# A change to a kernel

A Trainium2 kernel in raw Bass. Each change is traced through the code before it is run; then its result is given, and at the end why.

## The inputs

From the reference program:

~~~python
D_MODEL = 1024
BATCH = 1
SEQ = 512
DEPTH = 2
N_META = 16
GRID_W = 64
EPS = 1e-6
MLA_HEADS = D_MODEL // 128
MLA_NOPE = 64
MLA_ROPE = 32
MLA_V = 64
MLA_Q_RANK = D_MODEL // 4
MLA_KV_RANK = D_MODEL // 8
ROPE_THETA = 10000.0
Q_BLOCK = 128
NAT_HEADS = D_MODEL // 128
NAT_DIM = 64
WIN_ROWS = 8
WIN_COLS = 16
HY_WIDTH = D_MODEL // 2
HY_ORDER = 2
HY_SHORT = 3
HY_BANDS = 16
HY_EMB = 1 + 2 * HY_BANDS
HY_FFN = 64
HY_DIRS = 2
HY_TARGET = 1e-2
HY_MIN_RATE = math.log(1.0 / HY_TARGET) / 1.5
HY_MAX_RATE = math.log(1.0 / HY_TARGET) / 0.3
CF_WIDTH = D_MODEL // 2
CF_KERNEL = 31
MOE_GROUPS = 4
MOE_EXPERTS = 8
MOE_TOPK = 2
MOE_HIDDEN = D_MODEL // 4
A_IN_SIZES = (MLA_Q_RANK, MLA_KV_RANK, MLA_ROPE, NAT_HEADS * NAT_DIM, NAT_HEADS * NAT_DIM, NAT_HEADS * NAT_DIM)
A_OUT_WIDTH = MLA_HEADS * MLA_V + NAT_HEADS * NAT_DIM
C_IN_WIDTH = (HY_ORDER + 1) * HY_WIDTH + 2 * CF_WIDTH
C_OUT_WIDTH = HY_WIDTH + CF_WIDTH
~~~

The reference program's inputs, by name, type and shape:

~~~text
x: float32 [1, 512, 1024]
meta_tokens: float32 [16, 1024]
norm_mix: float32 [2, 1024]
norm_ffn: float32 [2, 1024]
norm_final: float32 [1024]
a_w_in: float32 [1, 1024, 1952]
mla_q_norm: float32 [1, 256]
mla_w_uq: float32 [1, 256, 768]
mla_kv_norm: float32 [1, 128]
mla_w_ukv: float32 [1, 128, 1024]
nat_rpb: float32 [1, 8, 15, 31]
a_w_out: float32 [1, 1024, 1024]
c_w_in: float32 [1, 1024, 2560]
hy_short_w: float32 [1, 3, 1536]
hy_short_b: float32 [1, 1536]
hy_ffn_w1: float32 [1, 33, 64]
hy_ffn_b1: float32 [1, 64]
hy_ffn_w2: float32 [1, 64, 64]
hy_ffn_b2: float32 [1, 64]
hy_ffn_w3: float32 [1, 64, 2048]
hy_sin_freq: float32 [1, 64]
hy_log_decay: float32 [1, 2, 2, 512]
hy_bias: float32 [1, 2, 512]
cf_dw_w: float32 [1, 31, 512]
cf_dw_b: float32 [1, 512]
cf_ln_g: float32 [1, 512]
cf_ln_b: float32 [1, 512]
c_w_out: float32 [1, 1024, 1024]
moe_w_group: float32 [2, 1024, 4]
moe_b_group: float32 [2, 4]
moe_w_router: float32 [2, 4, 1024, 8]
moe_b_router: float32 [2, 4, 8]
moe_w1: float32 [2, 4, 8, 1024, 256]
moe_w3: float32 [2, 4, 8, 1024, 256]
moe_w2: float32 [2, 4, 8, 256, 1024]
~~~

## The kernel

This version passes the check below. Parts that the changes do not touch are left out, as marked.

~~~python
import math
from contextlib import ExitStack
import numpy as np
import concourse.bass as bass
from concourse import mybir
F32 = mybir.dt.float32
I32 = mybir.dt.int32
ALU = mybir.AluOpType
ACT = mybir.ActivationFunctionType
AX = mybir.AxisListType
P = 128
D = 1024
KC = D // P
META = 16
SEQ = 512
T = META + SEQ
HT = T // 2
NT = 5
EPS = 1e-6
HEADS = 8
NOPE, ROPE, VD = 64, 32, 64
QK = NOPE + ROPE
QR, KVR = 256, 128
WIN_ROWS, WIN_COLS, GRID_W = 8, 16, 64
GROUPS, EXPERTS, HID = 4, 8, 256
NE = GROUPS * EXPERTS
NL = GROUPS + NE
# ... lines 28 to 30 left out
NX = (2 * T - 1) // CAP
SLOTS = (NE + NX) * CAP
HYW = 512
HYC = HYW // P
# ... lines 35 to 39 left out
FC = 5
FL = T // 2 + 1
FT = 3
# ... lines 43 to 46 left out
def rows_of(t):
    return P if t < 4 else META
# ... lines 49 to 52 left out
def time_cols(t):
    return slice(META + P * t, META + P * t + P) if t < 4 else slice(0, META)
def tile_cols(t):
    return slice(P * t, P * t + rows_of(t))
class Chain:
    def __init__(self, sem):
        self.sem, self.n = sem, 0
    def link(self, eng, ins):
        self.n += 1
        ins.then_inc(self.sem, 1)
        eng.wait_ge(self.sem, self.n)
def build(nc, A):
# ... lines 65 to 72 left out
    def clear(*sems):
        for s in sems:
# ... lines 75 to 79 left out
    with top:
        sb = scope_alloc(top)
        ps = top.enter_context(nc.psum_tensor("ps", [P, 8, 512], F32))
# ... lines 83 to 94 left out
        s_router = sem("router_loaded")
        router_loads = ((router_b, "router_b"), (later, "later"), (valid, "valid"), (first, "first"),
                        (expert_tab, "expert_tab"))
        dve_chain, act_chain = Chain(sem("dve_chain")), Chain(sem("act_chain"))
# ... lines 99 to 106 left out
        def load_gain(sp, gbc, gain):
            sp.dma_start(gbc[:, :], gain).then_inc(s_gain, 16)
# ... lines 109 to 114 left out
        with nc.Block() as block:
            @block.sync
            def _(sp):
                for t in range(NT):
                    sp.dma_start(h[0:rows_of(t), t, :], A["x"][0, P * t:P * t + P, :] if t < 4 else A["meta_tokens"]).then_inc(s_in[t], 16)
                load_gain(sp, gain0, A["norm_mix0"])
                sp.dma_start(ident[:, :], A["ident"]).then_inc(s_ident, 16)
                for dst, name in router_loads:
                    src = A[name]
                    sp.dma_start(dst[:, :] if len(src.shape) == 2 else dst[:, :, :], src).then_inc(s_router, 16)
# ... lines 125 to 135 left out
                dve.wait_ge(s_one, 2)
        def clear_slots(eng):
            rows = [xs[n:n + P, :] for n in range(0, SLOTS, P)] + [ys[n:n + P, :] for n in range(NE * CAP, SLOTS, P)]
# ... lines 139 to 145 stand in the diff
                al = scope_alloc(scope)
                ms, rt, rs = (al(f"{tag}_{n}", [P, NT]) for n in ("ms", "rt", "rs"))
                with nc.Block() as block:
                    @block.sync
                    def _(sp):
                        for dst, src, done in also:
                            sp.dma_start(dst, src).then_inc(done, 16)
                        if store is not None:
                            s_out = sem("output_stored")
                            for t in range(tiles):
                                sp.wait_ge(s_xn, t + 1)
                                sp.dma_start(store[0, P * t:P * t + P, :], xn[:, t, :]).then_inc(s_out, 16)
                            sp.wait_ge(s_out, 16 * tiles)
                    @block.scalar
                    def _(act):
                        act.wait_ge(s_ms, 1)
                        act.activation(rt[:, :], ms[:, :], ACT.Sqrt).then_inc(s_rt, 1)
                        if yT is not None:
                            for t in range(NT):
                                act.wait_ge(s_tp, 2 * t + 1)
                                act.copy(yT[:, 0:4, time_cols(t)],
                                         ps[:, (2 * t) % 8, :].rearrange("p (c n) -> p c n", c=4)[:, :, 0:rows_of(t)]
                                         ).then_inc(s_ea, 1)
                    @block.vector
                    def _(dve):
                        dve.wait_ge(s_squares, tiles)
                        dve.tensor_scalar(ms[:, :], ssq[:, :], 1.0 / D, EPS, ALU.mult, ALU.add).then_inc(s_ms, 1)
# ... lines 173 to 189 stand in the diff
                        if yT is None:
                            return
                        for t in range(NT):
                            r = rows_of(t)
                            pe.wait_ge(s_xn, t + 1)
                            xc = xn[0:r, t, :].rearrange("p (q c) -> p c q", c=KC)
                            for half in range(2):
                                if t == 4:
                                    pe.wait_ge(s_ed if half else s_ea, 1)
                                bank = (2 * t + half) % 8
# ... lines 200 to 205 stand in the diff
                sp.dma_start(wo[:, k, :], w[k * P:(k + 1) * P, :]).then_inc(s_wo, 16)
        def out_phase(tag, chunk, wo, s_wo, cols, tiles, prefetch, scratch):
            s_job, s_add = sem_again("out_product"), sem_again("out_added")
            with nc.Block() as block:
# ... lines 210 to 213 left out
                def _(pe):
                    pe.wait_ge(s_wo, 16 * KC)
                    for j in range(2 * tiles):
# ... lines 217 to 219 left out
                        for k in range(KC):
                            last = pe.matmul(ps[0:rows_of(t), j % 8, :], chunk(k)[:, cols(t)], wo[:, k, n * 512:(n + 1) * 512],
                                             start=k == 0, stop=k == KC - 1)
                        last.then_inc(s_job, 1)
                @block.vector
                def _(dve):
                    for j in range(2 * tiles):
                        t, n = divmod(j, 2)
                        r = rows_of(t)
# ... lines 229 to 231 left out
                    dve.wait_ge(s_add, 2 * tiles)
# ... lines 233 to 242 left out
        def expert_weights(L, ring_scope):
# ... lines 244 to 246 left out
            def ral(name, shape):
                return ring_scope.enter_context(nc.sbuf_tensor(f"m{L}_{name}", shape, F32, side="right"))
            w1, w3, w2 = ral("w1", [P, RING, KC, HID]), ral("w3", [P, RING, KC, HID]), ral("w2", [P, RING, 2, D])
# ... lines 250 to 256 left out
            gbc, scratch = ral("gain", [P, D]), ral("squares", [P, D])
            def prefetch(sp):
                load_gain(sp, gbc, A[f"norm_ffn{L}"])
# ... lines 260 to 262 left out
            return w1, w3, w2, s_w13, s_w2, load_w13, load_w2, gbc, scratch, prefetch
        def moe_phase(L, weights, ring_scope, tiles, ahead, gain):
            tag = f"m{L}_"
            def sems(*names):
                return [sem_again("moe_" + n) for n in names]
            with ExitStack() as moe:
                al = scope_alloc(moe)
                gate = al(tag + "gate", [P, 2, NT])
                posi = al(tag + "posi", [P, 2, NT], I32)
                xe = al(tag + "extra", [1, NX + 1], I32)
                with ExitStack() as scope:
                    al = scope_alloc(scope)
# ... lines 275 to 289 stand in the diff
            m4, oh4, g4, ohv = (al(tag + n, [P, NT, 4]) for n in ("m4", "oh4", "g4", "oh4_valid"))
            el, e2, eq = al(tag + "el", [P, NT, 8]), al(tag + "e2", [P, NT, 8]), al(tag + "eq", [P, NT, 8])
# ... lines 292 to 297 left out
            nt, ntb, cnt = al(tag + "nt", [NE, 1]), al(tag + "ntb", [NE, P]), al(tag + "count", [NE, 1])
            bcol, bend, ind, ind2 = al(tag + "bcol", [NE, 1]), al(tag + "bend", [NE, 1]), al(tag + "ind", [NE, NX]), al(tag + "ind2", [NE, NX])
            s_lg, s_ga, s_ex, s_M, s_cum, s_nt, s_base, s_ind, s_xe = sems(
                "logits", "differences", "exps", "choices", "ranks", "tiles", "bases", "extras", "extra_experts")
# ... lines 302 to 306 left out
            row = lambda ap, n: ap.unsqueeze(1).to_broadcast([P, NT, n])
            NB = (T - 1) // CAP
# ... lines 309 to 320 stand in the diff
                            pe.matmul(ps[:, 5, t * NE:(t + 1) * NE], ones[:, :], M[:, k, :], start=k == 0, stop=False)
                        pe.matmul(ps[:, 5, t * NE:(t + 1) * NE], later[:, :], M[:, t, :], start=t == 0, stop=True)
# ... lines 323 to 338 left out
                def _(dve):
                    def do(ins):
                        dve_chain.link(dve, ins)
# ... lines 342 to 345 left out
                    def both(*ins):
                        for i in ins:
                            i.then_inc(dve_chain.sem, 1)
                        dve_chain.n += len(ins)
                        dve.wait_ge(dve_chain.sem, dve_chain.n)
# ... lines 351 to 359 stand in the diff
                    tt(oh4[:, :, :], G, wide(col(GM), 4), ALU.is_equal)
                    tt(oh4[:, :, :], oh4[:, :, :], row(first[:, 0:4], 4), ALU.mult)
# ... lines 362 to 365 left out
                    both(dve.tensor_tensor(by_group(M[:, :, :]), by_group(Lg[:, :, GROUPS:NL]), each(oh4[:, :, :]), ALU.mult),
# ... lines 367 to 381 left out
                    both(*(dve.tensor_tensor(by_group(OH[:, k, :, :]), oh[:, k, :, :].unsqueeze(2).to_broadcast([P, NT, GROUPS, EXPERTS]),
# ... lines 383 to 421 left out
        def scatter_phase(tag, xn, posi, tiles):
            s_sc = sem(tag + "rows_scattered")
            with nc.Block() as block:
                @block.gpsimd
                def _(pool):
                    for t in range(tiles):
                        for k in range(2):
                            r = rows_of(t)
                            pool.indirect_dma_start(xs[:, :], bass.IndirectOffsetOnAxis(posi[0:r, k, t:t + 1], 0),
                                                    xn[0:r, t, :], None).then_inc(s_sc, 16)
                    pool.wait_ge(s_sc, 2 * tiles * 16)
        def expert_phase(tag, sems, weights, xe):
            w1, w3, w2, s_w13, s_w2, load_w13, load_w2 = weights[0:7]
            with ExitStack() as scope:
# ... lines 436 to 441 left out
                s_x = sems(*(f"x_{r}" for r in range(RING)))
                s_yo = sems("y_out_0", "y_out_1")
                s_tx, s_txc, s_ab, s_sg, s_hd, s_th, s_thc, s_y, s_yd = sems(
                    "x_turned", "xT_copied", "hidden_products", "silu_done", "hidden_ready", "hidden_turned", "hT_copied",
                    "y_product", "y_copied")
                s_ew, s_ex, s_eo = sems("extra_weights", "extra_x", "extra_y_out")
                s_turning, = sems("turning")
# ... lines 449 to 491 left out
                def silu(act, e, bank):
                    act.wait_ge(s_ab, e + 1)
                    act.activation(sg[UP, :], ps[C, bank, 0:HID], ACT.Silu).then_inc(s_sg, 1)
# ... lines 495 to 498 left out
                def hide(dve, e, bank):
                    dve.wait_ge(s_sg, e + 1)
                    dve.tensor_tensor(hd[:, :], sg[UP, :], ps[UP, bank, 0:HID], ALU.mult).then_inc(s_hd, 1)
# ... lines 502 to 673 left out
        with ExitStack() as last:
          al = scope_alloc(last)
          mT = al("mT", [P, KC, T])
          with ExitStack() as attn:
# ... lines 678 to 684 left out
            with ExitStack() as scope:
                al = scope_alloc(scope)
                yT = al("yT_a", [P, KC, T])
                R = 4
                s_w = [sem_again(f"projection_w{j}_loaded") for j in range(R)]
                wr = al("a1_w", [P, R, KC, P])
                with ExitStack() as s2:
                    xn = scope_alloc(s2)("xn_a", [P, NT, D])
# ... lines 693 to 700 left out
                s_wnv, s_job, s_ea, s_ed = sem("a1_wnv_loaded"), sem("a1_product"), sem("a1_act_copied"), sem("a1_dve_copied")
# ... lines 702 to 879 left out
            with ExitStack() as scope:
# ... lines 881 to 894 left out
                MLA_SCALE, NAT_SCALE = QK ** -0.5, NOPE ** -0.5
# ... lines 896 to 907 left out
                with nc.Block() as block:
# ... lines 909 to 916 left out
                    def _(pe):
                        for n in range(STEPS + PVLAG + NT):
# ... lines 919 to 935 left out
                            if m >= 0 and m % (2 * NT) == NT and m // NT < NH:
# ... lines 937 to 942 left out
                                for k in range(2):
                                    for kc in range(NT):
                                        for i in range(2):
                                            at = (g + i) % HEADS * VD
# ... lines 947 to 963 left out
                    def _(dve):
                        for n in range(STEPS + LAG):
                            if n < STEPS:
# ... lines 967 to 973 left out
                                if g >= HEADS and t == 0:
                                    dve.wait_ge(s_bias, HEADS)
                                    dve.wait_ge(s_tr, NT * (g - 1))
                                    if g < HEADS + 2:
                                        dve.memset(Pb[0:META, g % 2, 4, META:T], 0.0).then_inc(s_cl, 1)
# ... lines 979 to 983 left out
                                else:
                                    row = prob(n)
                                    if t < 4:
                                        bias = tb[:, g - HEADS, :, :].rearrange("p a b -> p (a b)")
                                        at = (6 - 2 * t) * GRID_W
                                        dve.scalar_tensor_tensor(
                                            out=row[:, META:T], in0=ps[0:r, 2 * s, :], scalar=NAT_SCALE,
                                            in1=bias[:, at:at + SEQ], op0=ALU.mult, op1=ALU.add).then_inc(dve_chain.sem, 1)
# ... lines 992 to 1008 left out
                    def _(act):
                        for n in range(STEPS + PVLAG + NT):
                            if NT * HEADS <= n - LAG < STEPS:
                                copy_turned(act, act.copy, n - LAG)
                            if n < STEPS:
# ... lines 1014 to 1018 left out
                                if g < HEADS:
                                    if t == 0 and g >= 2:
                                        act.wait_ge(s_tr, NT * (g - 1))
                                    act.activation(halves(prob(n)), pair(n % 2, slice(0, r)), ACT.Exp, bias=ng[0:r, b:b + 1],
                                                   scale=MLA_SCALE, accum_out=sm[0:r, b:b + 1]).then_inc(s_ex, 1)
# ... lines 1024 to 1044 left out
          weights = expert_weights(0, ring)
# ... lines 1046 to 1048 left out
        with ExitStack() as conv:
# ... lines 1050 to 1055 left out
            dft = al("dft", [P, 2, FT, FC * P])
            idft = al("idft", [P, 2 * FC, FL])
# ... lines 1058 to 1061 left out
            ntc = al("neg_time", [P, 2, FT])
            ck = al("ck", [P, FC])
# ... lines 1064 to 1067 left out
            with ExitStack() as scope:
                al = scope_alloc(scope)
                yT = al("yT_c", [P, KC, T])
                R = 6
                s_w = [sem_again(f"projection_w{j}_loaded") for j in range(R)]
                wr = al("c1_w", [P, R, KC, P])
                with ExitStack() as s2:
                    xn = scope_alloc(s2)("xn_c", [P, NT, D])
                    norm_phase("nrm2", gain, xn, yT, also=[(wr[:, j, :, :], A["wc"][j], s_w[j]) for j in range(R)])
                ahead.close()
# ... lines 1078 to 1084 stand in the diff
                cw = al("cf_w", [P, HYC, CFK])
                cb = al("cf_b", [P, HYC])
                s_dw = sem("c1_depthwise")
# ... lines 1088 to 1092 left out
                small = [(feat[:, :], "feat"), (w1[:, :], "hy_ffn_w1"), (w2[:, :], "hy_ffn_w2"), (vec[:, :], "hy_vec"),
                         (w3[0:HY_FFN, :, :], "hy_ffn_w3"), (eld[:, :, :], "log_decay"), (ntc[:, :, :], "neg_time"),
                         (ck[:, :], "ck"), (hb[:, :, :], "hy_bias")]
# ... lines 1096 to 1103 left out
                s_taps, s_pad, s_job, s_ea, s_ed, s_cv = (sem(f"c1_{n}") for n in (
                    "taps_loaded", "pads_set", "product", "act_copied", "gated", "short_done"))
                with nc.Block() as block:
                    @block.sync
                    def _(sp):
                        sp.dma_start(sw[:, :, :], A["short_w"]).then_inc(s_taps, 16)
                        sp.dma_start(sbias[:, :], A["short_b"]).then_inc(s_taps, 16)
                        sp.dma_start(cw[:, :, :], A["cf_w"]).then_inc(s_taps, 16)
                        sp.dma_start(cb[:, :], A["cf_b"]).then_inc(s_taps, 16)
                        for j in range(NJ):
                            if j >= R:
                                sp.wait_ge(s_job, j - R + 1)
                                sp.dma_start(wr[:, j % R, :, :], A["wc"][j]).then_inc(s_w[j % R], 16)
                            if j == 0:
                                for dst, name in small:
                                    sp.dma_start(dst, A[name]).then_inc(s_ld, 16)
                        sp.dma_start(dft[:, :, :, :], A["dft"]).then_inc(s_tables, 16)
                        sp.dma_start(idft[:, :, :], A["idft"]).then_inc(s_tables, 16)
                    @block.tensor
                    def _(pe):
                        for j in range(NJ):
# ... lines 1125 to 1131 stand in the diff
                                pe.wait_ge(s_ld, LD)
                                for n in range(2):
                                    last = pe.matmul(ps[HF, 6 + n, 0:FL], w1[:, :], feat[:, n * FL:(n + 1) * FL],
# ... lines 1135 to 1138 left out
                            elif j == 6:
                                pe.wait_ge(s_sin, 1)
                                pe.wait_ge(s_ed, 2)
# ... lines 1142 to 1147 left out
                            for n in range(2):
                                for c in range(KC):
                                    last = pe.matmul(ps[:, 2 * s + n, 0:HT], wr[:, j % R, c, :],
                                                     yT[:, c, n * HT:(n + 1) * HT], start=c == 0, stop=c == KC - 1)
                            last.then_inc(s_job, 1)
# ... lines 1153 to 1158 stand in the diff
                                act.activation(hid[HF, :, :], arg[:, :, :], ACT.Sin).then_inc(s_sin, 1)
                            if i == 3:
                                act.wait_ge(s_ld, LD)
# ... lines 1162 to 1164 left out
                            if i >= 2:
                                act.wait_ge(s_ed, i - 1)
                            act.activation(halves(sg[:, i % 2, :]), pair((2 * i) % 4), ACT.Sigmoid).then_inc(s_ea, 1)
                        for j in range(NHY):
                            act.wait_ge(s_job, NG + j + 1)
# ... lines 1170 to 1175 stand in the diff
                        def depthwise(count):
                            nonlocal taps
                            for n in range(taps, min(taps + count, CFK * HYC)):
# ... lines 1179 to 1183 left out
                                else:
                                    dve.wait_ge(s_dw, n - 1)
                                    ins = dve.scalar_tensor_tensor(out=cc[:, c, :], in0=x, scalar=cw[:, c, k:k + 1],
# ... lines 1187 to 1189 left out
                        def affine(k):
# ... lines 1191 to 1193 left out
                            dve_chain.link(dve, dve.tensor_scalar(arg[:, :, :], ps[HF, 6:8, 0:FL], vec[:, k:k + 1], vec[:, 2:3],
                                                                  ALU.add, ALU.mult))
                            dve_chain.link(dve, dve.tensor_scalar(kk[:, :, :], arg[:, :, :], 1.0 / (2 * math.pi), MAGIC, ALU.mult, ALU.add))
                            dve_chain.link(dve, dve.tensor_scalar(kk[:, :, :], kk[:, :, :], MAGIC, None, ALU.subtract))
                            for part in TURN:
                                dve_chain.link(dve, dve.scalar_tensor_tensor(out=arg[:, :, :], in0=kk[:, :, :], scalar=-part, in1=arg[:, :, :],
                                                                             op0=ALU.mult, op1=ALU.add))
                            dve.tensor_scalar(arg[:, :, :], arg[:, :, :], PI_IN, -PI_IN, ALU.min, ALU.max).then_inc(s_arg, 1)
                        dve_chain.link(dve, dve.memset(glu[:, :, :], 0.0))
                        dve_chain.link(dve, dve.memset(w3[HY_FFN:P, :, :], 0.0))
                        dve_chain.link(dve, dve.memset(hid[HY_FFN:P, :, :], 0.0))
                        dve.memset(xp[:, :, :], 0.0).then_inc(s_pad, 1)
                        dve.wait_ge(s_taps, 64)
                        dve.wait_ge(s_ld, LD)
                        affine(0)
                        for i in range(HYC):
                            dve.wait_ge(s_ea, i + 1)
                            dve.wait_ge(s_job, 2 * i + 2)
                            dve.tensor_tensor(halves(glu[:, i, PAD31:PAD31 + T]), pair((2 * i + 1) % 4), halves(sg[:, i % 2, :]),
                                              ALU.mult).then_inc(s_ed, 1)
                            dve.wait_ge(s_ed, i + 1)
                            if i == 1:
                                depthwise(20)
                            if i == 2:
# ... lines 1218 to 1232 stand in the diff
                            if j < NHY - 1:
                                depthwise(8)
                        depthwise(CFK * HYC)
                        dve.wait_ge(s_dw, CFK * HYC)
            with ExitStack() as scope:
                al = scope_alloc(scope)
                CD = al("CD", [P, 2 * FC, HYW])
                FS = al("FS", [P, 4 * FT, HYW])
                product = al("product", [P, 2 * FC, HYW])
                zt = al("zt", [P, 2, FT, HYW])
# ... lines 1243 to 1245 left out
                s_f, s_dec, s_fe, s_fs = (sem(f"c2_{n}") for n in ("filter_product", "decay", "filter_decayed", "filter_ready"))
                s_tp, s_zt, s_sp, s_se, s_ab, s_cx, s_iv, s_z = (sem(f"c2_{n}") for n in (
                    "z_turned", "z_copied", "spectrum", "spectrum_copied", "z_spectrum", "product_ready", "inverse", "z_ready"))
                s_zero, s_uv = sem("c2_padding_zero"), sem("c2_filter_sums")
                with nc.Block() as block:
                    def filters(pe, o, t):
                        n, r = FT * o + t, fold_rows(t)
                        if n:
                            pe.wait_ge(s_fe, n)
                        if o:
                            pe.wait_ge(s_cx, FC)
# ... lines 1257 to 1261 left out
                    def turn_z(pe, o):
                        pe.wait_ge(s_zf, HYC * (o + 1))
                        for i in range(2 * FT):
                            t, g = divmod(i, 2)
                            r = fold_rows(t)
                            if i >= 2:
                                pe.wait_ge(s_zt, 2 * FT * o + i - 1)
                            if o:
                                pe.wait_ge(s_z, HYC)
# ... lines 1271 to 1280 stand in the diff
                                pe.wait_ge(s_se, 2 * FC * o + i - 1)
# ... lines 1282 to 1299 stand in the diff
                                pe.wait_ge(s_cx, FC * o + m - 1)
                            for g in range(2):
                                for t in range(FT):
                                    last = pe.matmul(ps[0:r, 2 * (m % 2) + g, :], dft[:, g, t, m * P:m * P + r], zt[:, g, t, :],
# ... lines 1304 to 1315 stand in the diff
                    @block.tensor
                    def _(pe):
                        filters(pe, 0, 0)
                        turn_z(pe, 0)
                        for t in range(1, FT):
# ... lines 1321 to 1325 left out
                        for c in range(HYC):
                            if c < FT:
# ... lines 1328 to 1334 left out
                    def decays(act, o):
                        for t in range(FT):
                            r = fold_rows(t)
                            if FT * o + t >= 1:
                                act.wait_ge(s_fe, FT * o + t)
                            for v in range(2):
                                act.activation(dec[0:r, v, :, :], eld[0:r, o::2, :], ACT.Exp,
                                               scale=ntc[0:r, v, t:t + 1]).then_inc(s_dec, 1)
                    def copy_zt(act, o):
                        for i in range(2 * FT):
                            t, g = divmod(i, 2)
                            r = fold_rows(t)
                            act.wait_ge(s_tp, 2 * FT * o + i + 1)
                            if t == FT - 1:
                                act.wait_ge(s_zero, 1)
                            act.copy(zt[0:r, g, t, :], ps[0:r, 4 + g, :]).then_inc(s_zt, 1)
                    def scale_spectrum(act, o):
# ... lines 1352 to 1358 stand in the diff
                        for v in range(2):
                            act.activation(dec[0:r, v, :, :], eld[0:r, 0::2, :], ACT.Exp,
                                           scale=ntc[0:r, v, 0:1]).then_inc(s_dec, 1)
                        copy_zt(act, 0)
                        for t in range(1, FT):
                            r = fold_rows(t)
                            act.wait_ge(s_fe, t)
                            for v in range(2):
                                act.activation(dec[0:r, v, :, :], eld[0:r, 0::2, :], ACT.Exp,
                                               scale=ntc[0:r, v, t:t + 1]).then_inc(s_dec, 1)
                        scale_spectrum(act, 0)
                        decays(act, 1)
                        act.wait_ge(s_cx, FC)
# ... lines 1372 to 1374 left out
                    def _(pool):
                        pool.memset(zt[:, :, FT - 1, :], 0.0).then_inc(s_zero, 1)
                        pool.memset(product[:, 2 * (FC - 1):2 * FC, :], 0.0).then_inc(s_zero, 1)
                        for n in range(2 * FT):
                            r, t = fold_rows(n % FT), n % FT
                            if n == FT:
                                pool.wait_ge(s_sp, 2 * FC)
                            pool.wait_ge(s_uv, 2 * n + 2)
                            pool.tensor_tensor(FS[0:r, 4 * t:4 * t + 2, :], uv[0:r, 0, :, :], uv[0:r, 1, :, :], ALU.add).then_inc(s_fs, 1)
                    def fold_filters(dve, o, t):
# ... lines 1385 to 1391 left out
                        if o:
                            dve.wait_ge(s_cx, FC)
                            if t:
                                dve.wait_ge(s_z, t)
                        fil = tm[:, :, :].rearrange("p (v d) c -> p v d c", v=2)
                        dve.tensor_tensor(tm[0:r, :, :], ps[0:r, 0:4, :], dec[0:r, :, :, :].rearrange("p v d c -> p (v d) c"),
                                          ALU.mult).then_inc(s_fe, 1)
                        dve.wait_ge(s_fe, n + 1)
# ... lines 1400 to 1407 left out
                    def multiply_spectra(dve, o):
                        dve.wait_ge(s_uv, 2 * FT * (o + 1))
                        dve.wait_ge(s_zero, 2)
                        if o:
                            dve.wait_ge(s_z, HYC)
                        for m in range(FC):
                            bank = 2 * (m % 2)
                            r = spectrum_rows(m)
                            dve.wait_ge(s_ab, FC * o + m + 1)
                            dve.wait_ge(s_se, 2 * FC * o + 2 * m + 2)
                            if FC * o + m:
                                dve.wait_ge(s_cx, FC * o + m)
# ... lines 1420 to 1424 left out
                            for k, (at, odd) in enumerate(rows):
                                dve_chain.link(dve, dve.tensor_tensor(product[at, 2 * m + odd, :], tm[at, 0, :], tm[at, 1, :], ALU.subtract))
                                op = dve.tensor_tensor(product[at, 2 * m + 1 - odd, :], tm[at, 2, :], tm[at, 3, :], ALU.add)
                                if k == len(rows) - 1:
                                    op.then_inc(s_cx, 1)
                                else:
                                    dve_chain.link(dve, op)
                    def unfold(dve, o, c):
                        dve.wait_ge(s_iv, HYC * o + c + 1)
                        dve.wait_ge(s_cx, FC * (o + 1))
                        if not o:
                            dve.wait_ge(s_uv, 2 * (FT + min(c + 1, FT)))
                        if HYC * o + c:
                            dve.wait_ge(s_z, HYC * o + c)
                        bank = 4 + 2 * (c % 2)
                        t1 = tm[:, 2 * (c % 2):2 * (c % 2) + 2, :].rearrange("p a b -> p (a b)")[:, 0:T]
                        parts = ((slice(0, FL), slice(0, FL), ALU.add), (slice(FL, T), slice(FL - 2, 0, -1), ALU.subtract))
                        for at, mirror, op in parts:
                            ins = dve.scalar_tensor_tensor(out=t1[:, at], in0=hy[:, c, at], scalar=hb[:, o, c:c + 1],
                                                           in1=ps[:, bank, mirror], op0=ALU.mult, op1=ALU.add)
                        dve_chain.link(dve, ins)
                        for at, mirror, op in parts:
                            ins = dve.tensor_tensor(t1[:, at], t1[:, at], ps[:, bank + 1, mirror], op)
                        dve_chain.link(dve, ins)
                        dve.tensor_tensor(hy[:, c, :], t1, gates[:, HYC * o + c, :], ALU.mult).then_inc(s_z, 1)
                    @block.vector
                    def _(dve):
# ... lines 1452 to 1455 left out
                        for c in range(HYC):
# ... lines 1457 to 1459 left out
                            dve.wait_ge(s_z, c + 1)
# ... lines 1461 to 1465 left out
            with ExitStack() as scope:
# ... lines 1467 to 1475 left out
                weights = expert_weights(1, ring)
                JOBS = 2 * (NT - 1)
                with nc.Block() as block:
                    @block.sync
                    def _(sp):
                        for k in range(KC):
                            sp.dma_start(wo[:, k, :], A["c_w_out"][k * P:(k + 1) * P, :]).then_inc(s_wz if k < HYC else s_wc, 16)
                        sp.dma_start(lg[:, :, :], A["ln_gb"]).then_inc(s_ld, 16)
# ... lines 1484 to 1532 left out
                    def _(act):
# ... lines 1534 to 1536 left out
                        for c in range(HYC):
                            act.wait_ge(s_xc, c + 1)
                            act.activation(cc[:, c, :], cc[:, c, :], ACT.Silu, bias=lg[:, 1, c:c + 1],
                                           scale=lg[:, 0, c:c + 1]).then_inc(s_out, 1)
# ... lines 1541 to 1547 left out
        with ahead:
            xn = scope_alloc(ahead)("xn_out", [P, NT, D])
            norm_phase("nrm4", gain, xn, None, NT - 1, store=A["out"])
def tables():
# ... lines 1552 to 1573 left out
    count = np.where(n == T // 2, 0.5, 1.0)
    dft = np.zeros((FT * P, 2, FC * P))
# ... lines 1576 to 1661 left out
~~~

## The check

Each version is built for the chip and then run in the instruction-level simulator with its race detector on. The run must end, and the outputs must be finite and agree with the reference within bounds. A version can fail by a data race, a semaphore race, a deadlock, NaN or inf, wrong values, a read of memory that it has not written, or a refusal by the build. The simulator fills memory that was never written with NaN and refuses most reads of bytes that still belong to an earlier tile.

## Change 1, to the kernel above

~~~diff
--- before.py
+++ after.py
@@ -139,7 +139,8 @@
             for r in rows:
                 eng.dma_start(r, A["zeros"]).then_inc(s_clear, 16)
             eng.wait_ge(s_clear, 16 * len(rows))
-        def norm_phase(tag, gbc, xn, yT, tiles=NT, also=(), store=None):
+        LOGIT_BANK = 2
+        def norm_phase(tag, gbc, xn, yT, tiles=NT, also=(), store=None, router=None):
             s_ms, s_rt, s_xn = (sem_again(f"norm_{n}") for n in ("mean_ready", "root_ready", "xn_ready"))
             s_tp, s_ea, s_ed = sem_again("norm_turned"), sem_again("norm_act_copied"), sem_again("norm_dve_copied")
             with ExitStack() as scope:
@@ -173,17 +174,19 @@
                         dve.wait_ge(s_rt, 1)
                         dve_chain.link(dve, dve.reciprocal(rs[:, :], rt[:, :]))
                         dve.wait_ge(s_gain, 16)
-                        for t in range(NT if yT is not None else tiles):
-                            r = rows_of(t)
-                            dve.scalar_tensor_tensor(out=xn[0:r, t, :], in0=h[0:r, t, :], scalar=rs[0:r, t:t + 1],
-                                                     in1=gbc[0:r, :], op0=ALU.mult, op1=ALU.mult).then_inc(s_xn, 1)
-                        if yT is not None:
-                            for t in range(NT):
+                        count = NT if yT is not None else tiles
+                        for i in range(count + 1):
+                            if i < count:
+                                r = rows_of(i)
+                                dve.scalar_tensor_tensor(out=xn[0:r, i, :], in0=h[0:r, i, :], scalar=rs[0:r, i:i + 1],
+                                                         in1=gbc[0:r, :], op0=ALU.mult, op1=ALU.mult).then_inc(s_xn, 1)
+                            if i and yT is not None:
+                                t = i - 1
                                 dve.wait_ge(s_tp, 2 * t + 2)
                                 dve.tensor_copy(yT[:, 4:8, time_cols(t)],
                                                 ps[:, (2 * t + 1) % 8, :].rearrange("p (c n) -> p c n", c=4)[:, :, 0:rows_of(t)]
                                                 ).then_inc(s_ed, 1)
-                        else:
+                        if yT is None:
                             dve.wait_ge(s_xn, tiles)
                     @block.tensor
                     def _(pe):
@@ -200,6 +203,16 @@
                                 for c in range(4):
                                     last = pe.transpose(ps[:, bank, c * P:c * P + r], xc[:, 4 * half + c, :], ident[0:r, 0:r])
                                 last.then_inc(s_tp, 1)
+                        if router is not None:
+                            wr, s_loaded, count, s_lg = router
+                            pe.wait_ge(s_loaded, count)
+                            for t in range(NT):
+                                pe.wait_ge(s_ea, max(t, 1) + 1)
+                                pe.wait_ge(s_ed, t + 1)
+                                for c in range(KC):
+                                    last = pe.matmul(ps[0:rows_of(t), LOGIT_BANK, t * NL:(t + 1) * NL], yT[:, c, time_cols(t)], wr[:, c, :],
+                                                     start=c == 0, stop=c == KC - 1)
+                            last.then_inc(s_lg, 1)
             clear(s_gain, s_squares, s_ms, s_rt, s_xn, s_tp, s_ea, s_ed)
         def load_out_weights(sp, wo, w, s_wo):
             for k in range(KC):
@@ -275,15 +288,17 @@
                     xn = al(tag + "xn", [P, NT, D])
                     yT = al(tag + "yT", [P, KC, T])
                     wr = al(tag + "router_w", [P, KC, NL])
-                    norm_phase(f"nrm{2 * L + 1}", weights[-3], xn, yT, tiles, ((wr[:, :, :], A[f"router_w{L}"], s_router),))
-                    route_phase(L, tag, sems, al, yT, wr, gate, posi, xe)
+                    s_lg, = sems("logits")
+                    norm_phase(f"nrm{2 * L + 1}", weights[-3], xn, yT, tiles, ((wr[:, :, :], A[f"router_w{L}"], s_router),),
+                               router=(wr, s_router, 16 * (len(router_loads) + L + 1), s_lg))
+                    route_phase(L, tag, sems, al, gate, posi, xe)
                     scatter_phase(tag, xn, posi, tiles)
                 expert_phase(tag, sems, weights, xe)
                 ring_scope.close()
                 gbc = on_right(ahead, tag + "next_gain", [P, D])
                 combine_phase(tag, sems, gate, posi, tiles, gbc, gain)
                 return gbc
-        def route_phase(L, tag, sems, al, yT, wr, gate, posi, xe):
+        def route_phase(L, tag, sems, al, gate, posi, xe):
             br, val = router_b[:, L, :], valid[:, L, :]
             xrow = expert_tab[:, NE + 1:NE + 1 + NX]
             Lg = al(tag + "logits", [P, NT, NL])
@@ -309,12 +324,6 @@
             with nc.Block() as block:
                 @block.tensor
                 def _(pe):
-                    pe.wait_ge(s_router, 16 * (len(router_loads) + L + 1))
-                    for t in range(NT):
-                        for c in range(KC):
-                            last = pe.matmul(ps[0:rows_of(t), t, 0:NL], yT[:, c, time_cols(t)], wr[:, c, :],
-                                             start=c == 0, stop=c == KC - 1)
-                    last.then_inc(s_lg, 1)
                     pe.wait_ge(s_M, 1)
                     for t in range(NT):
                         for k in range(t):
@@ -351,9 +360,10 @@
                     do(dve.memset(Lg[:, NT - 1, :], 0.0))
                     dve.wait_ge(s_router, 16 * (len(router_loads) + L + 1))
                     dve.wait_ge(s_lg, 1)
-                    both(dve.tensor_tensor(Lg[:, 0:NT - 1, :], ps[:, 0:NT - 1, 0:NL],
+                    logits = ps[:, LOGIT_BANK, 0:NT * NL].rearrange("p (t n) -> p t n", t=NT)
+                    both(dve.tensor_tensor(Lg[:, 0:NT - 1, :], logits[:, 0:NT - 1, :],
                                            br.unsqueeze(1).to_broadcast([P, NT - 1, NL]), ALU.add),
-                         dve.tensor_tensor(Lg[0:META, NT - 1, :], ps[0:META, NT - 1, 0:NL], br[0:META, :], ALU.add))
+                         dve.tensor_tensor(Lg[0:META, NT - 1, :], logits[0:META, NT - 1, :], br[0:META, :], ALU.add))
                     G = Lg[:, :, 0:4]
                     reduce(col(GM), G, ALU.max)
                     dve.tensor_tensor(m4[:, :, :], G, wide(col(GM), 4), ALU.subtract).then_inc(s_ga, 1)
@@ -1078,7 +1088,7 @@
                 NJ, NG, NHY = 20, 8, 12
                 xp = al("c1_padded", [P, 2, T + 2])
                 glu = al("glu", [P, HYC, T + 2 * PAD31])
-                tap = al("c1_tap", [P, T])
+                tap = al("c1_tap", [P, 2, T])
                 sg = al("c1_sigmoid", [P, 2, T])
                 sw = al("short_w", [P, NHY, 3])
                 sbias = al("short_b", [P, NHY])
@@ -1125,7 +1135,7 @@
                             s = j % 4
                             if j >= 4:
                                 if j - 4 >= NG:
-                                    pe.wait_ge(s_ea, HYC + j - 4 - NG + 1)
+                                    pe.wait_ge(s_ea, HYC + 2 * (j - 4 - NG) + 1)
                                 else:
                                     pe.wait_ge(s_ed if j % 2 else s_ea, (j - 4) // 2 + 1)
                             if j == 1:
@@ -1153,6 +1163,7 @@
                     @block.scalar
                     def _(act):
                         act.wait_ge(s_pad, 1)
+                        act.wait_ge(s_taps, 64)
                         for i in range(HYC):
                             if i in (1, 3):
                                 act.wait_ge(s_arg, (i + 1) // 2)
@@ -1170,6 +1181,9 @@
                             if j >= 2:
                                 act.wait_ge(s_cv, j - 1)
                             act.copy(halves(xp[:, j % 2, 1:T + 1]), pair((NG + j) % 4)).then_inc(s_ea, 1)
+                            act.wait_ge(s_ea, HYC + 2 * j + 1)
+                            act.activation(tap[:, j % 2, :], xp[:, j % 2, 0:T], ACT.Identity, bias=sbias[:, j:j + 1],
+                                           scale=sw[:, j, 0:1]).then_inc(s_ea, 1)
                     @block.vector
                     def _(dve):
                         taps = 0
@@ -1218,15 +1232,12 @@
                                 affine(1)
                                 depthwise(20)
                         for j in range(NHY):
-                            x = xp[:, j % 2, :]
-                            dve.wait_ge(s_ea, HYC + j + 1)
-                            if j:
-                                dve.wait_ge(s_cv, j)
-                            dve_chain.link(dve, dve.tensor_scalar(tap[:, :], x[:, 0:T], sw[:, j, 0:1], sbias[:, j:j + 1], ALU.mult, ALU.add))
-                            dve_chain.link(dve, dve.scalar_tensor_tensor(out=tap[:, :], in0=x[:, 1:T + 1], scalar=sw[:, j, 1:2],
-                                                                         in1=tap[:, :], op0=ALU.mult, op1=ALU.add))
+                            x, y = xp[:, j % 2, :], tap[:, j % 2, :]
+                            dve.wait_ge(s_ea, HYC + 2 * j + 2)
+                            dve_chain.link(dve, dve.scalar_tensor_tensor(out=y, in0=x[:, 1:T + 1], scalar=sw[:, j, 1:2],
+                                                                         in1=y, op0=ALU.mult, op1=ALU.add))
                             dve.scalar_tensor_tensor(out=hy[:, j, :] if j < HYC else gates[:, j - HYC, :], in0=x[:, 2:T + 2], scalar=sw[:, j, 2:3],
-                                                     in1=tap[:, :], op0=ALU.mult, op1=ALU.add).then_inc(s_cv, 1)
+                                                     in1=y, op0=ALU.mult, op1=ALU.add).then_inc(s_cv, 1)
                             if j < HYC:
                                 dve.wait_ge(s_cv, j + 1)
                                 fold(dve, j)
@@ -1271,10 +1282,12 @@
                             for c in range(HYC):
                                 last = pe.transpose(ps[0:r, 4 + g, c * P:(c + 1) * P], zf[:, c, g, P * t:P * t + r], ident[:, :])
                             last.then_inc(s_tp, 1)
+                    def spectrum_bank(o):
+                        return 0 if o else 6
                     def filter_spectrum(pe, o):
                         pe.wait_ge(s_fs, 2 * FT * (o + 1))
                         if o:
-                            pe.wait_ge(s_z, HYC)
+                            pe.wait_ge(s_fe, 2 * FT)
                         for i in range(2 * FC):
                             m, g = divmod(i, 2)
                             if i >= 2:
@@ -1282,18 +1295,19 @@
                             sources = ((0, 1), (3, 2))[g]
                             if m < 4:
                                 for t in range(FT):
-                                    last = pe.matmul(ps[:, 6 + g, :], dft[:, g, t, m * P:(m + 1) * P],
+                                    last = pe.matmul(ps[:, spectrum_bank(o) + g, :], dft[:, g, t, m * P:(m + 1) * P],
                                                      FS[:, 4 * t + sources[m // 2], :], start=t == 0, stop=t == FT - 1)
                             else:
                                 for odd in range(2):
                                     at = 32 * odd
                                     for t in range(FT):
-                                        last = pe.matmul(ps[at:at + 32, 6 + g, :], dft[:, g, t, 4 * P + at:4 * P + at + 32],
+                                        last = pe.matmul(ps[at:at + 32, spectrum_bank(o) + g, :], dft[:, g, t, 4 * P + at:4 * P + at + 32],
                                                          FS[:, 4 * t + sources[odd], :], start=t == 0, stop=t == FT - 1)
                             last.then_inc(s_sp, 1)
                     def z_spectrum(pe, o):
                         pe.wait_ge(s_zt, 2 * FT * (o + 1))
                         pe.wait_ge(s_fe, FT * (o + 1))
+                        pe.wait_ge(s_se, 2 * FC * (o + 1))
                         for m in range(FC):
                             r = spectrum_rows(m)
                             if m >= 2:
@@ -1304,12 +1318,12 @@
                                                      start=t == 0, stop=t == FT - 1)
                             last.then_inc(s_ab, 1)
                     def inverse(pe, o, c):
-                        pe.wait_ge(s_cx, FC * (o + 1))
                         pe.wait_ge(s_se, 2 * FC * (o + 1))
                         if c >= 2:
                             pe.wait_ge(s_z, HYC * o + c - 1)
-                        for g in range(2):
-                            for m in range(FC):
+                        for m in range(FC):
+                            pe.wait_ge(s_cx, FC * o + m + 1)
+                            for g in range(2):
                                 last = pe.matmul(ps[:, 4 + 2 * (c % 2) + g, 0:FL], product[:, 2 * m + g, c * P:(c + 1) * P],
                                                  idft[:, 2 * m + g, :], start=m == 0, stop=m == FC - 1)
                         last.then_inc(s_iv, 1)
@@ -1352,7 +1366,7 @@
                         for i in range(2 * FC):
                             r = spectrum_rows(i // 2)
                             act.wait_ge(s_sp, 2 * FC * o + i + 1)
-                            act.mul(CD[0:r, i, :], ps[0:r, 6 + i % 2, :], ck[0:r, i // 2:i // 2 + 1]).then_inc(s_se, 1)
+                            act.mul(CD[0:r, i, :], ps[0:r, spectrum_bank(o) + i % 2, :], ck[0:r, i // 2:i // 2 + 1]).then_inc(s_se, 1)
                     @block.scalar
                     def _(act):
                         r = fold_rows(0)
~~~

### Trace

1. Hunks in order.
 - `norm_phase` gains `LOGIT_BANK = 2` and a `router` argument.
 - The DVE loop interleaves xn tile i with the yT copy of tile i-1 (`s_xn`, `s_tp`, `s_ed`).
 - PE gains the logit matmuls in the norm block: bank 2, columns t*36 to t*36+36, `s_ea`, `s_ed`, `s_router`, `s_lg`.
 - The caller creates `s_lg`. `route_phase` loses yT and wr, loses its logit matmuls and its PE wait on `s_router`, and reads logits from bank 2.
 - `tap` becomes [P, 2, T]; ACT computes the first short tap; `s_ea` now rises twice per hyena job.
 - `filter_spectrum` uses banks 0,1 for o=1 and waits `s_fe` instead of `s_z`; `z_spectrum` gains an `s_se` wait.
 - `inverse` runs m outer, g inner, with one `s_cx` wait per m; ACT `mul` follows the bank.

2. Norm DVE loop, count=5. i=0 writes xn0 (`s_xn`=1). i=1 writes xn1, then waits `s_tp`>=2, and PE reaches 2 from xn0 alone. i=3 writes xn3 and waits 6, which is tile 2. i=5 writes nothing and waits 10. PE's second half of t=4 waits `s_ed`>=1, met at i=1; its first half waits `s_ea`>=1, which ACT gives after `s_tp`>=1. No cycle. With yT None, i=tiles does nothing and `dve.wait_ge(s_xn, tiles)` still follows.

3. Bank 2 in the norm block. `bank = (2 * t + half) % 8` gives bank 2 to t=1, half 0 only, and ACT reads it as its second copy. The first logit group waits `s_ea`>=max(0,1)+1=2, so that read is complete. Do later copies share the bank? ACT reads 4, 6, 0 and DVE reads 3, 5, 7, 1. No conflict. Are the yT operands complete? Group t needs chunks 0:4 (`s_ea`>=t+1) and 4:8 (`s_ed`>=t+1): t=0 waits 2 and 1, t=2 waits 3 and 3, t=4 waits 5 and 5. Both halves are covered.

4. Accumulation. Five groups run one after another with `start=c == 0`. The Trainium skill's PSUM page says a first matmul clears bits over the bank, not data, so finished columns 0..35 survive the start at 36. No earlier group is still accumulating. 180 fp32 columns fit 512. t=4 writes 16 rows, and the reader takes `logits[0:META, NT - 1, :]`; rows 16 and up are never read, since Lg is cleared by `memset` first.

5. The weights wr. SP issues the `also` load in the same block. PE waits 16*(5+0+1)=96 for L=0 and 112 for L=1, both full totals at that point. The removed wait in route also covered `later`, which PE reads there; PE has already waited on the same totals one block earlier.

6. `s_lg` is fetched twice: `s_lg, = sems("logits")` in the caller and again in `route_phase`. Are these one semaphore? `sem_again`'s body is left out. Printed use shows it called by name repeatedly (`norm_*`, `projection_w*`), with clearing done by explicit `clear(...)`, which fits one semaphore per name. Were it a fresh one, DVE would hang at `dve.wait_ge(s_lg, 1)`. This remains a small residue. The norm's `clear` list leaves `s_lg` out, as needed. Its clear between layers is in unseen lines.

7. Route block: DVE reads bank 2 after `s_lg`>=1. PE's first work waits `s_M`>=1, which follows Lg's use, and goes to bank 5. Other unseen PE products come after that wait, so they cannot race the logit read.

8. Short convolution. ACT for job j waits `s_job`, then `s_cv`>=j-1 if j>=2, copies (`s_ea`=4+2j+1), waits for that value, then writes `tap[:, j%2, :]` (`s_ea`=4+2j+2). j=0: 5, 6. j=5: 15, 16. j=11: 27, 28. DVE waits `HYC + 2 * j + 2`, so both are complete. ACT reads `sw` and `sbias` after `act.wait_ge(s_taps, 64)`, the full count of four loads, and the xp pad after `s_pad`.

9. Is slot reuse safe? Job 2 overwrites xp0 and tap0 after `s_cv`>=1, which increments on the last DVE reader of job 0; that reader followed ACT's own tap read through `s_ea` 6. DVE's in-place update of y is linked through `dve_chain` before the last read. The removed `s_cv` wait protected the single tap; the two slots take its place, and the outputs go to distinct rows.

10. PE bank reuse: j=12 waits 4+0+1=5, the copy of job 8. j=15 waits 11, the copy of hyena job 3; j=19 waits 19, the copy of hyena job 7. j<12 keeps the gating waits, at most 4. No wait depends on a later job. ACT `Identity` computes scale*x+bias with [P,1] operands, a form the ScalarE page allows. Growth is 2112 bytes per partition; the full total cannot be formed from the printed lines.

11. `filter_spectrum(1)` in banks 0,1. The previous writer is filters(1, 2) across banks 0..3, read by the product that raises `s_fe` to 6; the new wait is `2 * FT`=6. multiply_spectra(0) had read banks 0..3 before filters(1, 0), which waits `s_cx`>=5. The dropped `s_z` wait guarded banks 6,7, no longer written here. ACT's CD overwrite is behind `act.wait_ge(s_cx, FC)`. At i=2 PE waits `s_se`>=11, so bank 0 has been read.

12. The `z_spectrum` wait on `s_se`>=10 or 20: can it deadlock if PE calls `z_spectrum` before `filter_spectrum`? The call order is left out. In the passing code m=2 already waited `s_cx`>=1, and that product waits `s_se`>=2, so the filter spectrum had to be earlier in PE's stream, likewise for o=1. The order question closes. For o=1 the new wait also protects banks 0,1 against ACT's reads.

13. `inverse`, o=0, c=0: m=0 waits `s_cx`>=1, m=2 waits 3, m=4 waits 5; o=1 waits 6 to 10. `s_cx` increments on the last op of chunk m, after its linked predecessors, so rows 2m and 2m+1 are complete. Padding zeros reach PE through DVE's `s_zero`>=2. The two interleaved groups sit in separate banks, 4 and 5 or 6 and 7, so neither start clears the other. `last` is m=4, g=1, and matmuls complete in order.

14. Does the earlier start expose banks 4..7? 4 and 5 from turn_z: `z_spectrum` waited `s_zt`>=6 or 12. 6 and 7 from the o=0 spectrum: `s_se`>=10. For o=1, banks 6,7 from inverse(0): `turn_z` waits `s_z`>=4. DVE still multiplying reads only banks 0..3. Product is overwritten at o=1 only after `s_z`>=4, hence after all o=0 inverses.

15. Weighing: no fault found. The riskiest new access is the logit matmul into bank 2 in the norm block, closed by `pe.wait_ge(s_ea, max(t, 1) + 1)`. Residual doubt rests on the unseen `sem_again` body and on space. The forecast is that it passes.

Verdict before the run: it passes the check (chance of passing: 88 in 100).

### Result

The version passed the check.

## Why change 1 passed

A near version failed with a data race:

~~~text
PsumBankConflict: PSUM bank conflict (core 0): Activation READ(ps) and the earlier PE WRITE(ps) both use PSUM bank 0, partitions 0-31, and nothing orders them: the earlier instruction is PE instruction #1219 and engine Activation is only synchronized with PE instructions through #1207.
Prior Instruction I-3522 :  PE Matmult out=[dt.float32@ps_set+64:[[4096, 128], [1, 36]]] in=[dt.float32@m0_router_w_set+252:[[288, 128], [1, 36]], dt.float32@m0_yT_set+3712:[[4224, 128], [1, 128]]] start_tensor_calc=False stop_tensor_calc=True tile_size=(128, 128) tile_position=(0, 0) 
[cut]
~~~

From that version to this one (the hunks that bear on the fault; one other is left out):

~~~diff
--- before.py
+++ after.py
@@ -140,6 +140,5 @@
                 eng.dma_start(r, A["zeros"]).then_inc(s_clear, 16)
             eng.wait_ge(s_clear, 16 * len(rows))
-        def logit_place(t):
-            return (2 * t if t < NT - 1 else 1), P // 2
+        LOGIT_BANK = 2
         def norm_phase(tag, gbc, xn, yT, tiles=NT, also=(), store=None, router=None):
             s_ms, s_rt, s_xn = (sem_again(f"norm_{n}") for n in ("mean_ready", "root_ready", "xn_ready"))
@@ -207,9 +208,8 @@
                             pe.wait_ge(s_loaded, count)
                             for t in range(NT):
-                                pe.wait_ge(s_ea, t + 1)
+                                pe.wait_ge(s_ea, max(t, 1) + 1)
                                 pe.wait_ge(s_ed, t + 1)
-                                bank, at = logit_place(t)
                                 for c in range(KC):
-                                    last = pe.matmul(ps[0:rows_of(t), bank, at:at + NL], yT[:, c, time_cols(t)], wr[:, c, :],
+                                    last = pe.matmul(ps[0:rows_of(t), LOGIT_BANK, t * NL:(t + 1) * NL], yT[:, c, time_cols(t)], wr[:, c, :],
                                                      start=c == 0, stop=c == KC - 1)
                             last.then_inc(s_lg, 1)
@@ -361,8 +361,8 @@
                     dve.wait_ge(s_router, 16 * (len(router_loads) + L + 1))
                     dve.wait_ge(s_lg, 1)
-                    at = logit_place(0)[1]
-                    both(dve.tensor_tensor(Lg[:, 0:NT - 1, :], ps[:, 0:2 * (NT - 1):2, at:at + NL],
+                    logits = ps[:, LOGIT_BANK, 0:NT * NL].rearrange("p (t n) -> p t n", t=NT)
+                    both(dve.tensor_tensor(Lg[:, 0:NT - 1, :], logits[:, 0:NT - 1, :],
                                            br.unsqueeze(1).to_broadcast([P, NT - 1, NL]), ALU.add),
-                         dve.tensor_tensor(Lg[0:META, NT - 1, :], ps[0:META, logit_place(NT - 1)[0], at:at + NL], br[0:META, :], ALU.add))
+                         dve.tensor_tensor(Lg[0:META, NT - 1, :], logits[0:META, NT - 1, :], br[0:META, :], ALU.add))
                     G = Lg[:, :, 0:4]
                     reduce(col(GM), G, ALU.max)
~~~

The easiest break is a logit matmul in a bank that the norm block is still copying out. ACT reads `ps[:, (2 * t) % 8, :]`, banks 0, 2, 4, 6 and again 0; DVE reads 1, 3, 5, 7 and 1. Bank 2 is therefore read once, by ACT's second copy, and `pe.wait_ge(s_ea, max(t, 1) + 1)` makes PE wait for it even at t=0.

The near version used `2 * t if t < NT - 1 else 1`, so tile 0's logits went to bank 0 after only `s_ea`>=1, while ACT's t=4 copy of bank 0 was still to come. The message prints the PE side: `ps_set+64` with 36 columns is bank 0 at offset `P // 2`, and weights +252 with yT +3712 give c=7, tile 0. PE #1219 is 12 past #1207, which fits four transposes of t=4's second half plus eight logit matmuls, so the unprinted ACT read is likely the t=4 copy.

The deciding rule is in the message and in the skill's PSUM page: two engines on one bank and quadrant need an order, even at disjoint columns. In the code, nothing made PE's tile 0 wait for the fifth copy. In bank 2 the five groups lie in separate columns, one after another, so each start clears bits but no finished data.

On a chip. No chip run of this version is shown, and a pass in the simulator leaves that open.

The trace in hindsight. The forecast was right. Step 3 decided it: it listed ACT's later banks as "4, 6, 0" and found bank 2 free after `s_ea`>=2. The recount agrees: 5 × 36 = 180 columns, router waits 96 and 112, `s_ea` 5 and 6 up to 27 and 28, PE waits 5, 11 and 19, `tap` growth 528 × 4 = 2112 bytes. Step 6 rested on the left-out body of `sem_again`, step 7 on unseen PE lines, and step 10 had no space total. The pass settles for the simulator that `s_lg` is reached, that no race is reported and that the space suffices.

When matmuls are moved into a block whose PSUM banks rotate, list every later read or write of the target bank and quadrant by every other engine, including the wrap-around trip, and check that each one is ordered against the new writes, for instance by a wait before the first new write that covers it, or by its engine waiting for an increment on the last new matmul or on a later PE matmul; disjoint columns do not help.
